# Transformer forward pass with mixing, attention, mixture of experts and convolution

A Trainium2 kernel in Tile, and a series of changes to it. Each change is traced through the code, then its result is given.

The kernel runs a mixing stage (`First`), a mixture-of-experts stage (`Moe`) and a two-layer stage (`Second`) on 256 tokens whose residual stays in `X`. Most weights are loaded through `raw`, which walks the pools in `k.rings`, and are either used as float32 (`Moe`) or split by `split` into `hi` and `lo` tiles of `k.sp`, with three matmuls per product. TensorE accumulates into PSUM banks of the tags `mm` and `acc`, four of each, and ScalarE, VectorE and GpSimd do the norms, activations and masks. `Moe.run` handles 64 tokens per expert, two experts to a pair, and `overflow` serves further tokens inside a runtime `If`. Generators interleave the parts in program order, and the dependencies between tiles and the slots of each tag order the engines.

## The kernel

This version passes the check below. Parts that the changes do not touch are left out, as marked.

~~~python
import math
from contextlib import ExitStack
import concourse.bass as bass
import concourse.tile as tile
from concourse import mybir
from concourse._compat import with_exitstack
from concourse.masks import make_identity
F32 = mybir.dt.float32
F32R = mybir.dt.float32r
I32 = mybir.dt.int32
AF = mybir.ActivationFunctionType
ALU = mybir.AluOpType
AX = mybir.AxisListType
PSUM = bass.MemoryType.PSUM
P = 128
D = 1024
S = 256
NEG = -1.0e30
PIECES = 4
HALF = "half"
_MAGIC = 1.5 * 2.0**23
_FREQ = [1.0 / 500000.0 ** (i / 8.0) for i in range(8)]
def _parts(x, n, bits):
    out = []
    for _ in range(n):
        m, e = math.frexp(x)
        v = math.ldexp(round(math.ldexp(m, bits)), e - bits)
        out.append(v)
        x -= v
    return out
_TURN = _parts(1.0 / (2.0 * math.pi), 4, 11)
_ROWS = [
# ... lines 33 to 37 left out
class K:
    def __init__(self, ctx, tc, a, out):
        self.tc, self.nc, self.a, self.out = tc, tc.nc, a, out
        nc = self.nc
        E = ctx.enter_context
        self.const = E(tc.tile_pool(name="const", bufs=1))
        self.small = E(tc.tile_pool(name="small", bufs=4))
        self.xs = E(tc.tile_pool(name="xs", bufs=4))
        self.rings = [(E(tc.tile_pool(name="ring", bufs=3)), 3)]
        self.ps = E(tc.tile_pool(name="ps", bufs=4, space=PSUM))
        self.ring2 = E(ExitStack())
        self.sp = None
        self.n = self.turn = 0
        self.ident = self.const.tile([P, P], F32, name="ident")
        make_identity(nc, self.ident)
        self.ones = self.const.tile([P, P], F32, name="ones")
        nc.gpsimd.memset(self.ones, 1.0)
        self.mhalf = self.const.tile([P, 16], F32, name="mhalf")
        nc.gpsimd.memset(self.mhalf, -0.5)
        self.X = self.const.tile([P, 2, D], F32, name="X")
    def name(self, s):
        self.n += 1
        return f"{s}_{self.n}"
    def mm(self, out, l, r, start, stop):
        self.nc.tensor.matmul(out, l, r, start=start, stop=stop, skip_group_check=True)
    def bank(self, tag="mm"):
        return self.ps.tile([P, 512], F32, tag=tag, name=self.name(tag), bufs=4)
    def rsqrt(self, out, in_, scale, eps, w):
        nc = self.nc
        t = self.small.tile([P, 16], F32, tag="rsq", name=self.name("rsq"))
        nc.vector.tensor_scalar(t[: in_.shape[0], :w], in_, scale, eps, op0=ALU.mult, op1=ALU.add)
        nc.gpsimd.tensor_tensor(out=out, in0=t[: in_.shape[0], :w], in1=self.mhalf[: in_.shape[0], :w], op=ALU.pow)
    def first_rows(self):
        nc, a = self.nc, self.a
        g0 = self.const.tile([16, P], F32, name="g0")
        for i, nm in enumerate(("norm_mix", "norm_mem")):
            nc.sync.dma_start(g0[8 * i : 8 * i + 8, :], a[nm].rearrange("a (r p) -> (a r) p", p=P))
        self.G0 = self.const.tile([P, 16], F32, name="G0")
        t = self.bank()
        nc.tensor.transpose(t[:, :16], g0, self.ident[:16, :16])
        nc.vector.tensor_copy(self.G0, t[:, :16])
    def rows_to_partitions(self):
        nc, a = self.nc, self.a
        g1 = self.const.tile([P, P], F32, name="g1")
        g2 = self.const.tile([32, P], F32, name="g2")
# ... lines 83 to 95 left out
        self.G = self.const.tile([P, P], F32, name="G")
        self.G2 = self.const.tile([P, 32], F32, name="G2")
# ... lines 98 to 102 left out
        self.grow = {nm: r for nm, r, _ in _ROWS}
    def load(self, src, pieces=1):
        n = src.shape[1]
        v = self.raw().rearrange("p (a b) -> p a b", a=n)
        for i in range(pieces):
            c = slice(i * n // pieces, (i + 1) * n // pieces)
            self.nc.sync.dma_start(v[:, c], src[:, c])
        return v
    def raw(self):
        order = [r for r, n in self.rings for _ in range(n)]
        self.turn += 1
        return order[self.turn % len(order)].tile([P, 2048], F32, tag="raw", name=self.name("raw"))
    def split(self, v):
        nc = self.nc
        k, n = v.shape[1], v.shape[2]
        hi = self.sp.tile([P, 2048], F32R, tag="hi", name=self.name("hi"))
        lo = self.sp.tile([P, 2048], F32R, tag="lo", name=self.name("lo"))
# ... lines 120 to 124 left out
        return hi.rearrange("p (a b) -> p a b", a=k), lo.rearrange("p (a b) -> p a b", a=k)
    def wcols(self, w, c0, n=256, pieces=1):
        self.wcols_last = self.split(self.load(w[:, c0 : c0 + n].rearrange("(k p) n -> p k n", p=P), pieces))
        return self.wcols_last
    def wrows(self, w, r0, c0=0, n=1024):
        kk = 2048 // n
        return self.split(self.load(w[r0 : r0 + kk * P, c0 : c0 + n].rearrange("(k p) n -> p k n", p=P)))
    def xpair(self):
        return tuple(self.xs.tile([P, 8, S], F32R, tag="x", name=self.name("x")) for _ in range(2))
    def hilo(self, hi, lo, src, scale=None):
        nc = self.nc
        if scale is None:
            h = nc.scalar.activation(hi, src, AF.Copy)
            l = nc.vector.tensor_tensor(out=lo, in0=src, in1=hi.bitcast(F32), op=ALU.subtract)
        else:
            h = nc.scalar.activation(hi, src, AF.Copy, scale=scale)
            l = nc.vector.scalar_tensor_tensor(out=lo, in0=src, scalar=scale, in1=hi.bitcast(F32), op0=ALU.mult, op1=ALU.subtract)
        return h.ins, l.ins
    def xT(self, X, outs, part=range(4)):
        nc = self.nc
        for k2 in part:
# ... lines 146 to 150 left out
            for kk in range(2):
                k = 2 * k2 + kk
                for (h, l), g in outs:
                    self.behind = self.hilo(h[:, k, :], l[:, k, :], b[:, kk * S : (kk + 1) * S], g[:, k : k + 1])
    def gain(self, nm, l=0):
        r = self.grow[nm] + 8 * l
        return self.G[:, r : r + 8]
    def stats(self, X, behind=None):
        nc = self.nc
        if behind is not None:
            with self.tc.issue_after(behind[0]):
                return self.stats(X)
        ss = self.small.tile([P, 2], F32, tag="ss", name=self.name("ss"))
        rs = self.small.tile([P, 2], F32, tag="rs", name=self.name("rs"))
        for t in range(2):
            junk = self.small.tile([P, D], F32, tag="junk", name=self.name("junk"), bufs=1)
            nc.scalar.activation(junk, X[:, t, :], AF.Square, accum_out=ss[:, t : t + 1])
        self.rsqrt(rs, ss, 1.0 / D, 1e-6, 2)
        return rs
    def tokens_to_rows(self, rs):
        nc = self.nc
        b = self.bank()
        for t in range(2):
            dg = self.small.tile([P, P], F32, tag="diag", name=self.name("diag"), bufs=2)
            nc.vector.tensor_scalar(dg, self.ident, rs[:, t : t + 1], None, op0=ALU.mult)
            self.mm(b[:, t * P : (t + 1) * P], self.ones, dg, True, True)
        o = self.small.tile([P, S], F32, tag="rsb", name=self.name("rsb"), bufs=2)
        nc.scalar.activation(o, b[:, :S], AF.Copy)
        return o
    def proj_T(self, bank, w, x, js=(0, 1), k_outer=False, more=None):
        (wh, wl), (xh, xl) = w, x
        ks = range(8)
        order = [(k, j) for k in ks for j in js] if k_outer else [(k, j) for j in js for k in ks]
        for n, (k, j) in enumerate(order):
            if n == 4 and more is not None:
                more()
            o = bank[:, j * S : (j + 1) * S]
            c = slice(j * P, (j + 1) * P)
            self.mm(o, wh[:, k, c], xh[:, k, :], k == 0 and (j == 0 or not k_outer), False)
            self.mm(o, wh[:, k, c], xl[:, k, :], False, False)
            self.mm(o, wl[:, k, c], xh[:, k, :], False, k == 7)
    def wtok(self, w, c0):
        return [self.wrows(w, 512 * kk, c0, 512) for kk in range(2)]
    def tok512(self, w, c0, x, tag="mm", pre=None, more=None):
        banks = [[self.bank(tag)] for _ in range(2)]
        for kk in range(2):
            if kk and more is not None:
                more()
            self.proj_tok(banks, pre[kk] if pre else self.wrows(w, 512 * kk, c0, 512), x, 4 * kk, 4, kk == 0, kk == 1)
        return [b[0] for b in banks]
    def proj_tok(self, banks, w, x, k0, nk, first, last, width=512, halves=None, ts=(0, 1)):
        (wh, wl), (xh, xl) = w, x
        for hf in range(len(banks[0])) if halves is None else halves:
            c = slice(hf * width, (hf + 1) * width)
            for t in ts:
                ts_ = slice(t * P, (t + 1) * P)
                o = banks[t][hf][:, :width]
                for k in range(nk):
                    self.mm(o, xh[:, k0 + k, ts_], wh[:, k, c], first and k == 0, False)
                    self.mm(o, xh[:, k0 + k, ts_], wl[:, k, c], False, False)
                    self.mm(o, xl[:, k0 + k, ts_], wh[:, k, c], False, last and k == nk - 1)
    def add_ring(self, name, n, side=None):
        pool = self.ring2.enter_context(self.tc.tile_pool(name=name, bufs=n, side=side, reuse_waits="tile"))
        self.rings.append((pool, n))
    def out_proj(self, w, x, order=(0, 1, 2, 3), ahead=None):
        nc = self.nc
        banks = [[self.bank("acc") for _ in range(2)] for _ in range(2)]
# ... lines 218 to 222 left out
        if ahead is not None:
            ahead()
        def add(hf):
            for t in range(2):
                o = self.X[:, t, hf * 512 : (hf + 1) * 512]
                nc.vector.tensor_tensor(out=o, in0=banks[t][hf], in1=o, op=ALU.add)
        yield from self.last(banks, wt, x, 2 * order[3], 2, add)
    def last(self, banks, w, x, k0, nk, add):
        self.proj_tok(banks, w, x, k0, nk, False, True, halves=(0,))
        add(0)
        self.proj_tok(banks, w, x, k0, nk, False, True, halves=(1,), ts=(0,))
        yield HALF
        self.proj_tok(banks, w, x, k0, nk, False, True, halves=(1,), ts=(1,))
        add(1)
    def turn_over(self, gen, outs):
        for v in gen:
            if v is HALF:
                self.xT(self.X, outs, range(2))
        return lambda: self.xT(self.X, outs, range(2, 4))
def softmax_rows(k, src, n, scale, pool, tag, sum_out=None):
    nc = k.nc
    mx = k.small.tile([P, 4], F32, tag="smx", name=k.name("smx"))
# ... lines 245 to 249 left out
    e = pool.tile([P, S], F32, tag=tag, name=k.name(tag))
# ... lines 251 to 253 left out
def step(*gens):
    for g in gens:
        next(g, None)
def drain(*gens):
    for g in gens:
        for _ in g:
            pass
class First:
    def __init__(self, k, ctx):
        self.k = k
        E, tc = ctx.enter_context, k.tc
        k.sp = E(tc.tile_pool(name="split1", bufs=2))
        self.wb = E(tc.tile_pool(name="mixb", bufs=1))
        self.w2 = E(tc.tile_pool(name="mix2", bufs=2))
        k.rings.append((E(tc.tile_pool(name="ring1", bufs=1)), 1))
    def tmp(self, nm, *shape):
        return self.w2.tile([P, *shape], F32, tag="w2k", name=self.k.name(nm), bufs=4)
    def constants(self, w1):
        k, nc, a = self.k, self.k.nc, self.k.a
        bias = w1.tile([P, 4, S], F32, name="alibi")
# ... lines 274 to 280 left out
        self.lng = w1.tile([P, 512], F32, name="lng")
        self.lnb = w1.tile([P, 512], F32, name="lnb")
        self.sgb = w1.tile([P, 4, P], F32, name="sgb")
# ... lines 284 to 286 left out
        self.sw = w1.tile([P, 4, P], F32, name="sw")
# ... lines 288 to 290 left out
        self.lq = w1.tile([1, 4, 64], F32, name="lq")
# ... lines 292 to 294 left out
    def lam(self, w1):
        k, nc, lq = self.k, self.k.nc, self.lq
        lm = w1.tile([1, 8], F32, name="lm")
        lp = w1.tile([1, 2, 64], F32, name="lp")
# ... lines 299 to 306 left out
        self.nlam = w1.tile([P, 1], F32, name="nlam")
        nc.vector.tensor_copy(self.nlam, b[:, 0:1])
    def head(self, h):
# ... lines 310 to 316 left out
        s = w2.tile([P, 2, 3 * P], F32, tag="ds", name=k.name("ds"))
        st = k.small.tile([P, 4, 2, 2], F32, tag="dst", name=k.name("dst"))
# ... lines 319 to 336 left out
        pT = w2.tile([P, 3, P], F32, tag="pT", name=k.name("pT"))
# ... lines 338 to 344 left out
        o = w2.tile([P, 2, P], F32, tag="do", name=k.name("do"))
# ... lines 346 to 355 left out
    def memory(self, m, mrs):
# ... lines 357 to 359 left out
        self.mkT = self.wb.tile([P, 8, S], F32, name="mkT")
        self.mv = self.wb.tile([P, 2, D], F32, name="mv")
# ... lines 362 to 405 left out
    def run(self, sec):
# ... lines 407 to 409 left out
        pool = tc.tile_pool(name="mixa", bufs=1, side="right")
# ... lines 411 to 413 left out
        uT = w1.tile([P, 4, S], F32, name="uT")
# ... lines 415 to 420 left out
        self.rs8 = k.small.tile([P, 2], F32, tag="rs8", name="rs8")
# ... lines 422 to 429 left out
        vn = w1.tile([P, 2, 512], F32, name="vn")
        for t in range(2):
            v, sq = self.tmp("gv", 4, P), self.tmp("gsq", 4, P)
            st = k.small.tile([P, 16], F32, tag="gst", name=k.name("gst"))
# ... lines 434 to 445 left out
        M = k.load(a["mem"][0].rearrange("(t p) d -> p t d", p=P))
        self.qT = w1.tile([P, 4, S], F32, name="qT")
        self.kT = w1.tile([P, 4, S], F32, name="kT")
# ... lines 449 to 459 left out
        self.val = w1.tile([P, 2, 512], F32, name="val")
# ... lines 461 to 471 left out
        for i in range(12):
            step(*at.get(i, []))
            step(mem)
            if i == 1:
                wt = k.bank()
                swT = w1.tile([P, 4, P], F32, name="swT")
# ... lines 478 to 503 left out
        def query(h):
            b = k.bank()
            k.proj_T(b, k.wcols(a["w_q_mem"][0], 256 * h), x, k_outer=h == 0)
            q = self.tmp("mq", 2, S)
            nc.scalar.activation(q, b.rearrange("p (a b) -> p a b", a=2), AF.Copy)
            heads.append(self.mem_head(h, q, rs16, "acc" if h < 2 else "mm"))
        rs = k.stats(X)
        rs16 = k.small.tile([P, 2], F32, tag="rs16", name="rs16")
        query(0)
# ... lines 513 to 528 left out
C = 64
class Moe:
    def __init__(self, k):
        self.k = k
    def route(self, w1, other):
        k, nc, a = self.k, self.k.nc, self.k.a
        X = k.X
        rev = w1.tile([P, 36], F32, name="rev")
        nc.gpsimd.iota(rev[:, :4], pattern=[[-1, 4]], base=4, channel_multiplier=0, allow_small_or_imprecise_dtypes=True)
        nc.gpsimd.iota(rev[:, 4:], pattern=[[-1, 32]], base=32, channel_multiplier=0, allow_small_or_imprecise_dtypes=True)
        self.iota = k.const.tile([P, P], F32, name="iota")
        nc.gpsimd.iota(self.iota, pattern=[[1, P]], base=0, channel_multiplier=0, allow_small_or_imprecise_dtypes=True)
        up = w1.tile([P, P], F32, name="up")
        nc.gpsimd.affine_select(out=up, in_=k.ones, pattern=[[1, P]], base=0, channel_multiplier=-1, compare_op=ALU.is_gt, fill=0.0)
        wr = w1.tile([P, 8, 36], F32, name="wr")
        nc.gpsimd.dma_start(wr[:, :, :4], a["w_router_group"][0].rearrange("(k p) n -> p k n", p=P))
        nc.gpsimd.dma_start(wr[:, :, 4:], a["w_router_expert"][0].rearrange("(k p) n -> p k n", p=P))
        br = w1.tile([P, 36], F32, name="br")
        nc.gpsimd.dma_start(br[:, :4], a["b_router_group"].broadcast_to([P, 4]))
        nc.gpsimd.dma_start(br[:, 4:], a["b_router_expert"].broadcast_to([P, 32]))
        g = k.gain("norm_ffn")
        step(other)
        tT = k.raw().rearrange("p (a b) -> p a b", a=8)
        for k2 in range(4):
# ... lines 553 to 559 left out
            nc.vector.tensor_scalar(tT[:, i + 1, :], b[:, S:], g[:, i + 1 : i + 2], None, op0=ALU.mult)
        rs = k.stats(X)
        lg = [k.bank() for _ in range(2)]
        for i in range(8):
            for t in range(2):
                k.mm(lg[t][:, :36], tT[:, i, t * P : (t + 1) * P], wr[:, i, :], i == 0, i == 7)
        L = w1.tile([P, 2, 36], F32, name="L")
# ... lines 567 to 574 left out
        def bc(v, *shape):
            return v.broadcast_to([P, *shape])
        def first_max(x, n, mx, oh, rv):
            nc.vector.tensor_reduce(out=mx, in_=x, axis=AX.X, op=ALU.max)
            tt(out=oh, in0=x, in1=bc(mx[:, :, None], 2, n), op=ALU.is_equal)
            tt(out=oh, in0=oh, in1=bc(rv[:, None, :], 2, n), op=ALU.mult)
            nc.vector.tensor_reduce(out=f, in_=oh, axis=AX.X, op=ALU.max)
            tt(out=oh, in0=oh, in1=bc(f[:, :, None], 2, n), op=ALU.is_equal)
        def vec(nm, *shape):
            return w1.tile([P, *shape], F32, name=nm)
# ... lines 585 to 609 left out
        self.slot = k.const.tile([P, 2, 32], F32, name="r_slot")
# ... lines 611 to 615 left out
        self.most = k.const.tile([P, 1], I32, name="most")
# ... lines 617 to 625 left out
        self.W = k.const.tile([P, 2, 32], F32, name="r_W")
        tt(out=self.W, in0=o1, in1=o2, op=ALU.add)
    def onehot(self, w2, slot, n, j0=0):
        k, nc = self.k, self.k.nc
        c = S // n if n > 1 else P
        oh = w2.tile([P, 2, S], F32R, tag="oh", name=k.name("oh"))[:, :, : n * c]
        for t in range(2):
            nc.vector.tensor_tensor(out=oh[:, t, :].rearrange("p (e j) -> p e j", e=n), in0=slot[:, t, :, None].broadcast_to([P, n, c]),
                                    in1=self.iota[:, None, :c].broadcast_to([P, n, c]), op=ALU.is_equal)
        return oh
    def gather(self, w2, oh):
        k, nc = self.k, self.k.nc
        g = k.gain("norm_ffn")
        n = oh.shape[2]
        xg = w2.tile([P, 8, S], F32, tag="xg", name=k.name("xg"))[:, :, :n]
        for k2 in range(4):
            b = k.bank()
            for kk in range(2):
                i = 2 * k2 + kk
                for t in range(2):
                    for j, tx in enumerate((self.th, self.tl)):
                        k.mm(b[:, kk * n : (kk + 1) * n], tx[:, t, i * P : (i + 1) * P], oh[:, t, :], t == 0 and j == 0, t == 1 and j == 1)
            i = 2 * k2
            nc.vector.tensor_tensor(out=xg[:, i : i + 2, :], in0=b[:, : 2 * n].rearrange("p (a b) -> p a b", a=2),
                                    in1=g[:, i : i + 2][:, :, None].broadcast_to([P, 2, n]), op=ALU.mult)
        return xg
    def scatter_side(self, w2, oh, W):
        k, nc = self.k, self.k.nc
        b = k.bank()
        ohf = oh.bitcast(F32)
        for t in range(2):
            nc.tensor.transpose(b[:, t * P : (t + 1) * P], ohf[:, t, :], k.ident)
        n = W.shape[2]
        for t in range(2):
            k.mm(b[:, S : S + n], ohf[:, t, :], W[:, t, :], t == 0, t == 1)
        ohT = w2.tile([P, S], F32R, tag="ohT", name=k.name("ohT"))
        ws = w2.tile([P, 1], F32, tag="ws", name=k.name("ws"))
        nc.scalar.activation(ohT, b[:, :S], AF.Copy)
        for j in range(n):
            p = slice(j * (P // n), (j + 1) * (P // n))
            nc.vector.tensor_copy(ws[p, :], b[p, S + j : S + j + 1])
        return ohT, ws
    def hidden(self, w2, gb, ub):
        k, nc = self.k, self.k.nc
        h = w2.tile([P, 512], F32, tag="mh", name=k.name("mh"))
        nc.scalar.activation(h, gb, AF.Silu)
        nc.vector.tensor_tensor(out=h, in0=h, in1=ub, op=ALU.mult)
        return h
    def hidden_T(self, w2, h):
        k, nc = self.k, self.k.nc
        hb = k.bank()
        for f in range(4):
            nc.tensor.transpose(hb[:, f * P : (f + 1) * P], h[:, f * P : (f + 1) * P], k.ident)
        hT = w2.tile([P, 4, P], F32, tag="mhT", name=k.name("mhT"))
        nc.scalar.activation(hT, hb.rearrange("p (f s) -> p f s", f=4), AF.Copy)
        return hT
    def combine(self, w2, y, ohT, ws):
        k, nc = self.k, self.k.nc
        yh = w2.tile([P, D], F32R, tag="yh", name=k.name("yh"))
        yl = w2.tile([P, D], F32R, tag="yl", name=k.name("yl"))
        for hf in range(2):
            c = slice(hf * 512, (hf + 1) * 512)
            k.hilo(yh[:, c], yl[:, c], y[hf], ws)
        def go(halves=(0, 1)):
            for hf in halves:
                c = slice(hf * 512, (hf + 1) * 512)
                for t in range(2):
                    b = k.bank("acc")
                    k.mm(b, ohT[:, t * P : (t + 1) * P], yh[:, c], True, False)
                    k.mm(b, ohT[:, t * P : (t + 1) * P], yl[:, c], False, True)
                    nc.vector.tensor_tensor(out=k.X[:, t, c], in0=b, in1=k.X[:, t, c], op=ALU.add)
        return go
    def load(self, w, half, rows, pool=None):
        src = w[half * rows * P : (half + 1) * rows * P, :].rearrange("(k p) n -> p k n", p=P)
        if pool is None:
            return self.k.load(src)
        t = self.k.xs.tile([P, 8, S], F32, tag="x", name=self.k.name("oraw"))
        v = t.rearrange("p a b -> p (a b)").rearrange("p (a b) -> p a b", a=rows)
        self.k.nc.sync.dma_start(v, src)
        return v
    def pair(self, w2, e, xg, side, pending):
        k, nc, a = self.k, self.k.nc, self.k.a
        o = (e % 4) * C
        banks = []
        for nm in ("w_gate", "w_up"):
            b = k.bank()
            for half in range(2):
                w = [self.load(a[nm][0, e + j], half, 4) for j in range(2)]
                for i in range(4):
                    kk = 4 * half + i
                    for j in range(2):
                        k.mm(b[j * C : (j + 1) * C, :], xg[:, kk, o + j * C : o + (j + 1) * C], w[j][:, i, :], kk == 0, kk == 7)
            banks.append(b)
        h = self.hidden(w2, *banks)
        if pending is not None:
            pending()
        hT = self.hidden_T(w2, h)
        y = [k.bank("acc") for _ in range(2)]
        for hf in range(2):
            w = [k.load(a["w_down"][0, e + j, :, hf * 512 : (hf + 1) * 512].rearrange("(k p) n -> p k n", p=P)) for j in range(2)]
            for f in range(4):
                for j in range(2):
                    k.mm(y[hf][j * C : (j + 1) * C, :], hT[:, f, j * C : (j + 1) * C], w[j][:, f, :], f == 0, f == 3)
        return self.combine(w2, y, *side)
    def overflow(self, w2):
        k, nc, a, tc = self.k, self.k.nc, self.k.a, self.k.tc
        most = nc.values_load(self.most[0:1, 0:1], min_val=0, max_val=S)
        with tc.If(most > C):
            with tc.For_i(0, 32, 1) as e:
                se = w2.tile([P, 2, 1], F32, tag="se", name=k.name("se"))
                we = w2.tile([P, 2, 1], F32, tag="we", name=k.name("we"))
                nc.vector.tensor_copy(se, self.slot[:, :, bass.ds(e, 1)])
                nc.vector.tensor_copy(we, self.W[:, :, bass.ds(e, 1)])
                for r in range(2):
                    nc.vector.tensor_scalar(se, se, -float(C if r == 0 else P), None, op0=ALU.add)
                    oh = self.onehot(w2, se, 1)
                    xg = self.gather(w2, oh)
                    ohT, ws = self.scatter_side(w2, oh, we)
                    banks = []
                    for nm in ("w_gate", "w_up"):
                        b = k.bank()
                        for half in range(2):
                            w = self.load(a[nm][0, bass.ds(e, 1)].rearrange("o k n -> (o k) n"), half, 4)
                            for i in range(4):
                                k.mm(b, xg[:, 4 * half + i, :], w[:, i, :], half + i == 0, half + i == 4)
                        banks.append(b)
                    hT = self.hidden_T(w2, self.hidden(w2, *banks))
                    y = [k.bank("acc") for _ in range(2)]
                    for half in range(2):
                        w = self.load(a["w_down"][0, bass.ds(e, 1)].rearrange("o k n -> (o k) n"), half, 2)
                        for i in range(2):
                            for hf in range(2):
                                k.mm(y[hf], hT[:, 2 * half + i, :], w[:, i, hf * 512 : (hf + 1) * 512], half + i == 0, half + i == 2)
                    self.combine(w2, y, ohT, ws)()
    def run(self):
        k, nc, tc = self.k, self.k.nc, self.k.tc
        with ExitStack() as ctx:
            w2 = ctx.enter_context(tc.tile_pool(name="moe2", bufs=2, reuse_waits="tile"))
            k.rings.append((ctx.enter_context(tc.tile_pool(name="ring3", bufs=4, reuse_waits="tile")), 4))
            pending = None
            for q in range(8):
                oh = self.onehot(w2, self.slot[:, :, 4 * q : 4 * q + 4], 4)
                xg = self.gather(w2, oh)
                for p in range(2):
                    e = 4 * q + 2 * p
                    side = self.scatter_side(w2, oh[:, :, p * P : (p + 1) * P], self.W[:, :, e : e + 2])
                    pending = self.pair(w2, e, xg, side, pending)
                if q == 2:
                    pending()
                    pending = None
                    self.overflow(w2)
        del k.rings[1:]
        k.ring2.close()
        return pending
class Ffn:
    def __init__(self, k, w2, wg, wu, wd):
        self.k, self.w2, self.w = k, w2, (wg, wu, wd)
        self.pre = None
    def ahead(self):
        self.pre = [self.k.wcols(w, 0) for w in self.w[:2]]
    def run(self, x, more, stats, ahead=None):
        k, w2, nc = self.k, self.w2, self.k.nc
        wg, wu, wd = self.w
        acc = [[k.bank("acc") for _ in range(2)] for _ in range(2)]
        nch = wg.shape[1] // 256
        xh, xl = x
        def products(o, ws, kk, j, i, start):
            f = slice(j * P, (j + 1) * P)
            wh, wl = ws[i]
            k.mm(o, wh[:, kk, f], xh[:, kk, :], start, False)
            k.mm(o, wh[:, kk, f], xl[:, kk, :], False, False)
            k.mm(o, wl[:, kk, f], xh[:, kk, :], False, kk == 7)
        def gate_up(ws, j):
            b = k.bank()
            for i in range(2):
                for kk in range(8):
                    products(b[:, i * S : (i + 1) * S], ws, kk, j, i, kk == 0)
            return b
        def weights(c):
            return [k.wcols(w, 256 * c) for w in (wg, wu)]
        def hidden(banks):
            hh = w2.tile([P, 2, S], F32R, tag="hh", name=k.name("hh"))
            hl = w2.tile([P, 2, S], F32R, tag="hl", name=k.name("hl"))
            for j in range(2):
                g = w2.tile([P, S], F32, tag="g", name=k.name("g"), bufs=3)
                nc.vector.tensor_tensor(out=g, in0=banks[j][:, :S], in1=rsb, op=ALU.mult)
                nc.scalar.activation(g, g, AF.Silu)
                nc.vector.tensor_tensor(out=g, in0=g, in1=banks[j][:, S:], op=ALU.mult)
                k.hilo(hh[:, j, :], hl[:, j, :], g)
            return hh, hl
        def down(c, h):
            k.proj_tok(acc, k.wrows(wd, 256 * c), h, 0, 2, c == 0, False)
        def add(hf):
            for t in range(2):
                o = k.X[:, t, hf * 512 : (hf + 1) * 512]
                nc.vector.scalar_tensor_tensor(out=o, in0=acc[t][hf], scalar=half[:, t : t + 1], in1=o, op0=ALU.mult, op1=ALU.add)
        ws = self.pre or weights(0)
        b0 = [k.bank() for _ in range(2)]
        for kk in range(8):
            if kk == 2:
                more()
            for j in range(2):
                for i in range(2):
                    products(b0[j][:, i * S : (i + 1) * S], ws, kk, j, i, kk == 0 and i == 0)
        ws = weights(1)
        rs = stats()
        half = k.small.tile([P, 2], F32, tag="half", name=k.name("half"))
        nc.vector.tensor_scalar(half, rs, 0.5, None, op0=ALU.mult)
        yield
        b1 = [gate_up(ws, 0)]
        rsb = k.tokens_to_rows(rs)
        h = hidden(b0)
        b1.append(gate_up(ws, 1))
        prev = hidden(b1)
        down(0, h)
        yield
        for c in range(2, nch):
            ws = weights(c)
            h = hidden([gate_up(ws, j) for j in range(2)])
            down(c - 1, prev)
            prev = h
            yield
        w = k.wrows(wd, 256 * (nch - 1))
        if ahead is not None:
            ahead()
        yield from k.last(acc, w, prev, 0, 2, add)
def head_norm(k, pool, v, src, scale):
    nc = k.nc
    n = v.shape[1]
    sq = pool.tile([P, n, 64], F32, tag=f"hsq{n}", name=k.name("hsq"))
    st = k.small.tile([P, 32], F32, tag="hst", name=k.name("hst"))
    nc.scalar.activation(sq.rearrange("p h d -> p (h d)"), src, AF.Square, scale=scale)
    nc.scalar.activation(v.rearrange("p h d -> p (h d)"), src, AF.Copy, scale=scale)
    nc.vector.tensor_reduce(out=st[:, :n], in_=sq, axis=AX.X, op=ALU.add)
    k.rsqrt(st[:, 16 : 16 + n], st[:, :n], 1.0 / 64, 1e-6, n)
    nc.vector.tensor_tensor(out=v, in0=v, in1=st[:, 16 : 16 + n][:, :, None].broadcast_to([P, n, 64]), op=ALU.mult)
class Second:
    def __init__(self, k):
        self.k = k
        self.kv = []
    def mem_kv(self, l, w2):
        k, nc, a, w1 = self.k, self.k.nc, self.k.a, self.k.const
        M = k.load(a["mem_2"][0].rearrange("(t p) d -> p t d", p=P))
        m = k.xpair()
        k.xT(M, [(m, k.gain("mem_norm_g_2", l))])
        rs = k.stats(M)
        yield
        banks = [[k.bank()] for _ in range(2)]
        for kk in range(2):
            k.proj_tok(banks, k.wrows(a["w_mem_kv_2"][l], 512 * kk, 0, 512), m, 4 * kk, 4, kk == 0, kk == 1)
            yield
        kT = w1.tile([P, 2, S], F32, name=f"nkT{l}")
        v = w1.tile([P, 2, S], F32, name=f"nv{l}")
        gg = w1.tile([P, 1], F32, name=f"ngg{l}")
        nc.vector.tensor_tensor(out=gg, in0=k.G2[:, 18 + 2 * l : 19 + 2 * l], in1=k.G2[:, 19 + 2 * l : 20 + 2 * l], op=ALU.mult)
        kk = w2.tile([P, 2, 4, 64], F32, tag="nk", name=k.name("nk"), bufs=1)
# ... lines 882 to 891 left out
    def mem_attention(self, l, banks, rs, cat):
        k, nc, w2 = self.k, self.k.nc, self.w2
        kT, v = self.kv[l]
        q = w2.tile([P, 2, 4, 64], F32, tag="nk", name=k.name("nq"), bufs=1)
# ... lines 896 to 902 left out
        qT = w2.tile([P, 2, S], F32, tag="nqT", name=k.name("nqT"), bufs=1)
        nc.scalar.activation(qT, pt.rearrange("p (i t) -> p i t", i=2), AF.Copy)
        yield
        for i in range(2):
# ... lines 907 to 914 left out
            for j in range(2):
# ... lines 916 to 919 left out
                pT = w2.tile([P, 2, S], F32, tag="npT", name=k.name("npT"))
# ... lines 921 to 930 left out
    def softmax(self, src, n):
        e, rc = softmax_rows(self.k, src, n, 0.125, self.w2, "ne")
        self.k.nc.vector.tensor_scalar(e[:, :n], e[:, :n], rc, None, op0=ALU.mult)
        return e
    def conv_weights(self, c1):
        k, nc, a = self.k, self.k.nc, self.k.a
        src = a["a_dw_kernel_2"][0].rearrange("w o c -> w (o c)")
        self.wc = c1.tile([P, 6, 32], F32, name="wc")
        self.mask = c1.tile([P, 32], F32, name="cmask")
# ... lines 940 to 951 left out
    def conv(self, c1, x, more, cat, pre):
        k, nc, a = self.k, self.k.nc, self.k.a
        w_in = a["a_w_in_2"][0]
        h = c1.tile([P, 6, 288], F32, name="ch")
        y = c1.tile([P, 6, S], F32, name="cy")
# ... lines 957 to 959 left out
        def shifted(i0):
            h4 = c1.tile([P, 2, 4, 284], F32, tag="ch4", name=k.name("ch4"), bufs=2)
            for s in range(4):
                for b in range(4):
                    nc.scalar.dma_start(h4[32 * s : 32 * s + 32, :, b, :], h[32 * b : 32 * b + 32, i0 : i0 + 2, s : s + 284])
            h4s[i0], h4s[i0 + 1] = h4[:, 0], h4[:, 1]
        def taps(i):
            w = c1.tile([P, 4, 8, 32], F32, tag="wst", name=k.name("wst"), bufs=2)
            nc.gpsimd.tensor_tensor(out=w.rearrange("p g j c -> p (g j) c"), in0=self.wc[:, i, :, None].broadcast_to([P, 32, 32]),
                                    in1=self.mask[:, None, :].broadcast_to([P, 32, 32]), op=ALU.mult)
            return w
        def conv_pe(i, w):
            bk = k.bank()
            for j in range(8):
                for b in range(4):
                    k.mm(bk[32 * b : 32 * b + 32, :S], w[:, b, j, :], h4s[i][:, b, 4 * j : 4 * j + S], j == 0, j == 7)
            nc.scalar.activation(y[:, i, :], bk[:, :S], AF.Identity, bias=k.G2[:, i : i + 1])
        def glu(c, ba, bg):
            g = c1.tile([P, 2, S], F32, tag="cg", name=k.name("cg"))
            u = c1.tile([P, 2, S], F32, tag="cu", name=k.name("cu"))
            nc.vector.tensor_tensor(out=g, in0=bg.rearrange("p (a b) -> p a b", a=2), in1=rsb2, op=ALU.mult)
            nc.scalar.activation(g, g, AF.Sigmoid)
            nc.vector.tensor_tensor(out=u, in0=ba.rearrange("p (a b) -> p a b", a=2), in1=rsb2, op=ALU.mult)
            nc.vector.tensor_tensor(out=h[:, 2 * c : 2 * c + 2, 30:286], in0=u, in1=g, op=ALU.mult)
            shifted(2 * c)
        for c in range(3):
            ba, bg = k.bank(), k.bank()
            wa, wg = pre if c == 0 else (k.wcols(w_in, 256 * c), k.wcols(w_in, 768 + 256 * c))
            k.proj_T(ba, wa, x, k_outer=c == 0, more=more if c == 0 else None)
            if c == 0:
                rs = k.stats(k.X, k.behind)
            k.proj_T(bg, wg, x)
            if c == 0:
                rsb2 = k.tokens_to_rows(rs)[:, None, :].broadcast_to([P, 2, S])
            glu(c, ba, bg)
            if c == 0:
                ws = [taps(0), taps(1)]
                banks = [[k.bank("acc")] for _ in range(2)]
                k.proj_tok(banks, k.wcols(w_in, 1536), x, 0, 8, True, True, 256)
                att = self.mem_attention(0, [bb[0][:, :S] for bb in banks], rs, cat)
                step(att)
            if c == 1:
                step(att)
        mb = k.bank("acc")
        for i in range(6):
            conv_pe(i, ws.pop(0))
            if i < 4:
                ws.append(taps(i + 2))
            if i > 0:
                k.mm(mb[:, :S], k.ones, y[:, i - 1, :], i == 1, False)
        step(att)
        k.mm(mb[:, :S], k.ones, y[:, 5, :], False, True)
        mean = c1.tile([P, S], F32, name="cmean")
        nc.scalar.activation(mean, mb[:, :S], AF.Copy, scale=1.0 / 768)
        step(att, att, att)
        hs = h[:, :, 30:286]
        vb = k.bank("acc")
        for i in range(6):
            nc.vector.tensor_tensor(out=y[:, i, :], in0=y[:, i, :], in1=mean, op=ALU.subtract)
# ... lines 1019 to 1022 left out
        rv = k.small.tile([P, 2], F32, tag="rs", name="crs")
# ... lines 1024 to 1031 left out
    def rope_tables(self, w1):
        k, nc, a = self.k, self.k.nc, self.k.a
        pi = w1.tile([P, 2], I32, name="pos_i")
        for t in range(2):
            nc.scalar.dma_start(pi[:, t : t + 1], a["positions_2"][0:1, t * P : (t + 1) * P].rearrange("o p -> p o"))
        gr = w1.tile([P, 2, 16], F32, name="rope_g")
        nc.scalar.dma_start(gr[:, 0, :], a["k_norm_g_2"].rearrange("(o d) -> o d", o=1)[:, :16].broadcast_to([P, 16]))
        nc.scalar.dma_start(gr[:, 1, :], a["b_q_norm_g_2"][:, :16].broadcast_to([P, 16]))
        fr = w1.tile([P, 8], F32, name="freq")
# ... lines 1041 to 1043 left out
        for i in range(2):
            g = w1.tile([P, 1], F32, name=f"rope_pg{i}")
# ... lines 1046 to 1051 left out
        pf = w1.tile([P, 2], F32, name="pos_f")
        nc.gpsimd.tensor_copy(pf, pi)
        ang = w1.tile([P, 2, 8], F32, name="ang")
        tt(out=ang, in0=pf[:, :, None].broadcast_to([P, 2, 8]), in1=fr[:, None, :].broadcast_to([P, 2, 8]), op=ALU.mult)
        ah = w1.tile([P, 2, 8], F32R, name="ang_h")
        al = w1.tile([P, 2, 8], F32, name="ang_l")
# ... lines 1058 to 1060 left out
        p = w1.tile([P, n, 16], F32, name="turn_p")
        r = w1.tile([P, n, 16], F32, name="turn_r")
# ... lines 1063 to 1069 left out
        f = w1.tile([P, 2, 16], F32, name="turns")
        q = w1.tile([P, 2, 16], F32, name="turns_r")
# ... lines 1072 to 1077 left out
        sc = w1.tile([P, 2, 2, 8], F32, name="sincos")
        nc.scalar.activation(sc.rearrange("p i t f -> p i (t f)"), f, AF.Sin, scale=6.283185)
        yield
        self.tab = w1.tile([P, 2, 2, 2, 2, 8], F32, name="rope_tab")
# ... lines 1082 to 1086 left out
    def rope(self, w1, v, t, which):
        k, nc = self.k, self.k.nc
        n = v.shape[1]
        r = w1.tile([P, 2, n, 16], F32, tag=f"rope{n}", name=k.name("rope"), bufs=2)
# ... lines 1091 to 1096 left out
    def heads(self, w1, banks, h0, rs, which, dst):
# ... lines 1098 to 1100 left out
        for t in range(2):
            v = w1.tile([P, n, 64], F32, tag=f"bk{n}", name=k.name("bk"), bufs=2)
# ... lines 1103 to 1112 left out
    def keys(self, w1, x, rs):
        k, a = self.k, self.k.a
        self.kT = w1.tile([P, 6, S], F32, name="bkT")
        g1 = self.heads(w1, k.tok512(a["w_kv_2"], 0, x), 0, rs, 0, self.kT)
        step(g1)
        banks = [[k.bank()] for _ in range(2)]
        k.proj_tok(banks, k.wcols(a["w_kv_2"], 512), x, 0, 8, True, True, 256)
        g2 = self.heads(w1, [b[0][:, :S] for b in banks], 8, rs, 0, self.kT)
        step(g2)
        yield
        yield
        drain(g1, g2)
    def values(self, w1, x, rs):
        k, nc, a = self.k, self.k.nc, self.k.a
        self.v = w1.tile([P, 2, 768], F32, name="bv")
# ... lines 1128 to 1139 left out
    def head_pair(self, w1, i, cat):
# ... lines 1141 to 1154 left out
        for j in range(2):
# ... lines 1156 to 1159 left out
            pT = w1.tile([P, 3 * P], F32, tag="bpT", name=k.name("bpT"), bufs=3)
# ... lines 1161 to 1170 left out
    def attention(self, w1, x, more, xk, rsk, w_o, pre, ahead):
        k, nc, a = self.k, self.k.nc, self.k.a
        w = a["b_w_in_2"][0]
        self.qT = w1.tile([P, 6, S], F32, name="bqT")
# ... lines 1175 to 1200 left out
    def run(self, pending):
        k, nc, a, tc = self.k, self.k.nc, self.k.a, self.k.tc
        X = k.X
        with ExitStack() as ctx:
            E = ctx.enter_context
            k.sp = E(tc.tile_pool(name="split2", bufs=3, reuse_waits="tile"))
            w1 = E(tc.tile_pool(name="sec1", bufs=1, reuse_waits="tile"))
            self.w2 = w2 = E(tc.tile_pool(name="sec2", bufs=2, reuse_waits="tile"))
            F = {(n, l): Ffn(k, w2, *(a[f"ffn{n}_w_{m}_2"][l] for m in ("gate", "up", "down"))) for n in (1, 2) for l in (0, 1)}
            fg = w1.tile([P, 8], F32, name="fg")
# ... lines 1211 to 1218 left out
            def both():
                r1 = k.stats(X, k.behind)
                with tc.issue_after(k.behind[1]):
                    for t in range(2):
                        nc.vector.scalar_tensor_tensor(out=X[:, t, :], in0=X[:, t, :], scalar=r1[:, t : t + 1], in1=fgr, op0=ALU.mult, op1=ALU.mult)
                rs = k.stats(X)
                nc.vector.tensor_tensor(out=rs, in0=rs, in1=r1, op=ALU.mult)
                return rs
            def stats():
                return k.stats(X, k.behind)
            pre = []
            with tc.tile_pool(name="conv1", bufs=1, reuse_waits="tile") as c1:
# ... lines 1231 to 1235 left out
                x = k.xpair()
                more = k.turn_over(f, [(x, k.gain("mix_norm_g_2", 0))])
                cat = k.xpair()
                self.conv(c1, x, more, cat, pre)
                x = k.xpair()
                f = F[2, 0]
                more = k.turn_over(k.out_proj(a["w_o_2"][0], cat, (3, 0, 1, 2), f.ahead), [(x, k.gain("ffn2_norm_g_2", 0))])
            b1 = E(tc.tile_pool(name="sec1b", bufs=1, reuse_waits="tile"))
            f = f.run(x, more, stats, F[1, 1].ahead)
            step(f, f, f)
            rt = self.rope_tables(b1)
            self.identr = b1.tile([P, P], F32R, name="identr")
            nc.scalar.activation(self.identr, k.ident, AF.Copy)
            m = b1.tile([P, P], F32, name="maskf")
            self.maskr = b1.tile([P, P], F32R, name="maskr")
# ... lines 1251 to 1255 left out
            x, xk = k.xpair(), k.xpair()
            more = k.turn_over(f, [(x, k.gain("ffn1_norm_g_2", 1)), (xk, k.gain("kv_norm_g_2"))])
            rsk = []
            def shared():
                rsk.append(k.stats(X, k.behind))
                return rsk[0]
            pre = []
            f = F[1, 1].run(x, more, shared, lambda: pre.extend(k.wtok(a["b_w_in_2"][0], 0)))
            step(f, f)
            ks = self.keys(b1, xk, rsk[0])
            step(ks, f, ks, f)
            drain(ks)
            x = k.xpair()
            more = k.turn_over(f, [(x, k.gain("mix_norm_g_2", 1))])
            f = F[2, 1]
            out = self.attention(b1, x, more, xk, rsk[0], a["w_o_2"][1], pre, f.ahead)
            x = k.xpair()
            more = k.turn_over(out, [(x, k.gain("ffn2_norm_g_2", 1))])
            def store(hf):
                c = slice(hf * 512, (hf + 1) * 512)
                for t in range(2):
                    nc.sync.dma_start(k.out[0, t * P : (t + 1) * P, c], X[:, t, c])
            for v in f.run(x, more, stats):
                if v is HALF:
                    store(0)
            store(1)
@with_exitstack
def body(ctx, tc, a, out):
    k = K(ctx, tc, a, out)
    nc = tc.nc
    for t in range(2):
# ... lines 1287 to 1296 left out
def kernel(**inputs):
# ... lines 1298 to 1302 left out
    for name, v in inputs.items():
        v = np.ascontiguousarray(v)
        arrays[f"in_{name}_dram"] = v
        aps[name] = nc.dram_tensor(f"in_{name}_dram", v.shape, mybir.dt.from_np(v.dtype), kind="ExternalInput").ap()
    out = nc.dram_tensor("out_0_dram", (1, S, D), F32, kind="ExternalOutput").ap()
# ... lines 1308 to 1312 left out
~~~

## The check

Each version is built for the chip and then run in the instruction-level simulator with its race detector on. The run must end, and the outputs must be finite and agree with the reference within bounds. A version can fail by a data race (a PSUM bank conflict among them), a semaphore race, a deadlock, NaN or inf, wrong values, a read of memory that it has not written, or a refusal by the build. The simulator fills memory that was never written with NaN and refuses most reads of bytes that still belong to an earlier tile. Tile gives a tile its slot at its first write; tiles of one tag take their slots in the order in which the code first writes them, while other ready work may be reordered; a deadlock over slots is found when the kernel is built.

## Change 1, to the kernel above

~~~diff
--- before.py
+++ after.py
@@ -789,21 +789,29 @@
         acc = [[k.bank("acc") for _ in range(2)] for _ in range(2)]
         nch = wg.shape[1] // 256
         xh, xl = x
-        def products(o, ws, kk, j, i, start):
-            f = slice(j * P, (j + 1) * P)
-            wh, wl = ws[i]
-            k.mm(o, wh[:, kk, f], xh[:, kk, :], start, False)
-            k.mm(o, wh[:, kk, f], xl[:, kk, :], False, False)
-            k.mm(o, wl[:, kk, f], xh[:, kk, :], False, kk == 7)
-        def gate_up(ws, j):
-            b = k.bank()
-            for i in range(2):
-                for kk in range(8):
-                    products(b[:, i * S : (i + 1) * S], ws, kk, j, i, kk == 0)
-            return b
-        def weights(c):
-            return [k.wcols(w, 256 * c) for w in (wg, wu)]
-        def hidden(banks):
+        fac = []
+        def gate_up(c):
+            ws = self.pre or [k.wcols(w, 256 * c) for w in (wg, wu)]
+            self.pre = None
+            banks = [k.bank() for _ in range(2)]
+            grp = [(j, i) for j in range(2) for i in range(2)]
+            order = [(kk, j, i) for kk in range(8) for j, i in grp] if c == 0 else [(kk, j, i) for j, i in grp for kk in range(8)]
+            for n, (kk, j, i) in enumerate(order):
+                if c == 0 and n == 8:
+                    more()
+                o = banks[j][:, i * S : (i + 1) * S]
+                wh, wl = ws[i]
+                f = slice(j * P, (j + 1) * P)
+                k.mm(o, wh[:, kk, f], xh[:, kk, :], kk == 0 and (i == 0 or c > 0), False)
+                k.mm(o, wh[:, kk, f], xl[:, kk, :], False, False)
+                k.mm(o, wl[:, kk, f], xh[:, kk, :], False, kk == 7)
+            if c == 0:
+                self.pre = [k.wcols(w, 256) for w in (wg, wu)]
+                rs = stats()
+                half = k.small.tile([P, 2], F32, tag="half", name=k.name("half"))
+                nc.vector.tensor_scalar(half, rs, 0.5, None, op0=ALU.mult)
+                fac.extend((k.tokens_to_rows(rs), half))
+            rsb = fac[0]
             hh = w2.tile([P, 2, S], F32R, tag="hh", name=k.name("hh"))
             hl = w2.tile([P, 2, S], F32R, tag="hl", name=k.name("hl"))
             for j in range(2):
@@ -813,36 +821,15 @@
                 nc.vector.tensor_tensor(out=g, in0=g, in1=banks[j][:, S:], op=ALU.mult)
                 k.hilo(hh[:, j, :], hl[:, j, :], g)
             return hh, hl
-        def down(c, h):
-            k.proj_tok(acc, k.wrows(wd, 256 * c), h, 0, 2, c == 0, False)
         def add(hf):
             for t in range(2):
                 o = k.X[:, t, hf * 512 : (hf + 1) * 512]
-                nc.vector.scalar_tensor_tensor(out=o, in0=acc[t][hf], scalar=half[:, t : t + 1], in1=o, op0=ALU.mult, op1=ALU.add)
-        ws = self.pre or weights(0)
-        b0 = [k.bank() for _ in range(2)]
-        for kk in range(8):
-            if kk == 2:
-                more()
-            for j in range(2):
-                for i in range(2):
-                    products(b0[j][:, i * S : (i + 1) * S], ws, kk, j, i, kk == 0 and i == 0)
-        ws = weights(1)
-        rs = stats()
-        half = k.small.tile([P, 2], F32, tag="half", name=k.name("half"))
-        nc.vector.tensor_scalar(half, rs, 0.5, None, op0=ALU.mult)
-        yield
-        b1 = [gate_up(ws, 0)]
-        rsb = k.tokens_to_rows(rs)
-        h = hidden(b0)
-        b1.append(gate_up(ws, 1))
-        prev = hidden(b1)
-        down(0, h)
-        yield
-        for c in range(2, nch):
-            ws = weights(c)
-            h = hidden([gate_up(ws, j) for j in range(2)])
-            down(c - 1, prev)
+                nc.vector.scalar_tensor_tensor(out=o, in0=acc[t][hf], scalar=fac[1][:, t : t + 1], in1=o, op0=ALU.mult, op1=ALU.add)
+        prev = None
+        for c in range(nch):
+            h = gate_up(c)
+            if prev is not None:
+                k.proj_tok(acc, k.wrows(wd, 256 * (c - 1)), prev, 0, 2, c == 1, False)
             prev = h
             yield
         w = k.wrows(wd, 256 * (nch - 1))
@@ -988,9 +975,8 @@
             k.proj_T(ba, wa, x, k_outer=c == 0, more=more if c == 0 else None)
             if c == 0:
                 rs = k.stats(k.X, k.behind)
+                rsb2 = k.tokens_to_rows(rs)[:, None, :].broadcast_to([P, 2, S])
             k.proj_T(bg, wg, x)
-            if c == 0:
-                rsb2 = k.tokens_to_rows(rs)[:, None, :].broadcast_to([P, 2, S])
             glu(c, ba, bg)
             if c == 0:
                 ws = [taps(0), taps(1)]
@@ -1261,7 +1247,7 @@
                 return rsk[0]
             pre = []
             f = F[1, 1].run(x, more, shared, lambda: pre.extend(k.wtok(a["b_w_in_2"][0], 0)))
-            step(f, f)
+            step(f)
             ks = self.keys(b1, xk, rsk[0])
             step(ks, f, ks, f)
             drain(ks)
~~~

The change folds the first, second and later chunks of Ffn.run into one gate_up(c), which loads chunk 1's weights into self.pre before the first yield, calls tokens_to_rows earlier and starts keys after one step of f instead of two. Two things are to be checked: whether the k.sp tiles that keys takes while self.pre is unread get slots without a circular wait, and whether every accumulation group in banks and acc starts exactly once.

In `Second`, `k.sp` is `split2`: three slots for `hi` and three for `lo`. Before the first yield, `gate_up(0)` issues all of chunk 0's matmuls, and then `self.pre = [k.wcols(w, 256) for w in (wg, wu)]` takes two slots that only `gate_up(1)` reads. In its first step `keys` makes three splits: two `wrows` in `tok512` and one `wcols`. Chunk 0's finished matmuls leave the third slot free, and each of these splits is read by a `proj_tok` issued before the next is written. Those matmuls read `xk`, which `turn_over` and `more()` filled, and nothing of chunk 1, so one slot serves all three.

In chunk 0, `kk` is outermost and start is set once per bank, at `i == 0`. By the Trainium skill's PSUM page this clears the written-bits of the whole 2 KiB bank, so the first matmul of `i == 1` overwrites. For `c > 0` each `(j, i)` finishes its eight `kk` before the next start. The four `acc` banks get start only at `c == 1`, with chunk 0; later chunks and `k.last` pass False.

Verdict: it passes the check.

Result: the version passed the check.

## Change 2, to the kernel above

~~~diff
--- before.py
+++ after.py
@@ -1,5 +1,6 @@
 import math
 from contextlib import ExitStack
+from itertools import chain
 import concourse.bass as bass
 import concourse.tile as tile
 from concourse import mybir
@@ -527,6 +528,7 @@
         step(out, heads[3])
         drain(out)
 C = 64
+RING3 = 4
 class Moe:
     def __init__(self, k):
         self.k = k
@@ -695,22 +697,31 @@
                     k.mm(b, ohT[:, t * P : (t + 1) * P], yl[:, c], False, True)
                     nc.vector.tensor_tensor(out=k.X[:, t, c], in0=b, in1=k.X[:, t, c], op=ALU.add)
         return go
-    def load(self, w, half, rows, pool=None):
+    def load(self, w, half, rows, own=False):
         src = w[half * rows * P : (half + 1) * rows * P, :].rearrange("(k p) n -> p k n", p=P)
-        if pool is None:
+        if not own:
             return self.k.load(src)
         t = self.k.xs.tile([P, 8, S], F32, tag="x", name=self.k.name("oraw"))
         v = t.rearrange("p a b -> p (a b)").rearrange("p (a b) -> p a b", a=rows)
         self.k.nc.sync.dma_start(v, src)
         return v
-    def pair(self, w2, e, xg, side, pending):
-        k, nc, a = self.k, self.k.nc, self.k.a
+    def weights(self, e):
+        a = self.k.a
+        for nm in ("w_gate", "w_up"):
+            for half in range(2):
+                for j in range(2):
+                    yield self.load(a[nm][0, e + j], half, 4)
+        for hf in range(2):
+            for j in range(2):
+                yield self.k.load(a["w_down"][0, e + j, :, hf * 512 : (hf + 1) * 512].rearrange("(k p) n -> p k n", p=P))
+    def pair(self, w2, e, xg, side, pending, ws):
+        k = self.k
         o = (e % 4) * C
         banks = []
-        for nm in ("w_gate", "w_up"):
+        for _ in range(2):
             b = k.bank()
             for half in range(2):
-                w = [self.load(a[nm][0, e + j], half, 4) for j in range(2)]
+                w = [next(ws), next(ws)]
                 for i in range(4):
                     kk = 4 * half + i
                     for j in range(2):
@@ -722,7 +733,7 @@
         hT = self.hidden_T(w2, h)
         y = [k.bank("acc") for _ in range(2)]
         for hf in range(2):
-            w = [k.load(a["w_down"][0, e + j, :, hf * 512 : (hf + 1) * 512].rearrange("(k p) n -> p k n", p=P)) for j in range(2)]
+            w = [next(ws), next(ws)]
             for f in range(4):
                 for j in range(2):
                     k.mm(y[hf][j * C : (j + 1) * C, :], hT[:, f, j * C : (j + 1) * C], w[j][:, f, :], f == 0, f == 3)
@@ -745,14 +756,14 @@
                     for nm in ("w_gate", "w_up"):
                         b = k.bank()
                         for half in range(2):
-                            w = self.load(a[nm][0, bass.ds(e, 1)].rearrange("o k n -> (o k) n"), half, 4)
+                            w = self.load(a[nm][0, bass.ds(e, 1)].rearrange("o k n -> (o k) n"), half, 4, True)
                             for i in range(4):
                                 k.mm(b, xg[:, 4 * half + i, :], w[:, i, :], half + i == 0, half + i == 4)
                         banks.append(b)
                     hT = self.hidden_T(w2, self.hidden(w2, *banks))
                     y = [k.bank("acc") for _ in range(2)]
                     for half in range(2):
-                        w = self.load(a["w_down"][0, bass.ds(e, 1)].rearrange("o k n -> (o k) n"), half, 2)
+                        w = self.load(a["w_down"][0, bass.ds(e, 1)].rearrange("o k n -> (o k) n"), half, 2, True)
                         for i in range(2):
                             for hf in range(2):
                                 k.mm(y[hf], hT[:, 2 * half + i, :], w[:, i, hf * 512 : (hf + 1) * 512], half + i == 0, half + i == 2)
@@ -760,20 +771,22 @@
     def run(self):
         k, nc, tc = self.k, self.k.nc, self.k.tc
         with ExitStack() as ctx:
+            k.rings.append((ctx.enter_context(tc.tile_pool(name="ring3", bufs=RING3, reuse_waits="tile")), RING3))
             w2 = ctx.enter_context(tc.tile_pool(name="moe2", bufs=2, reuse_waits="tile"))
-            k.rings.append((ctx.enter_context(tc.tile_pool(name="ring3", bufs=4, reuse_waits="tile")), 4))
             pending = None
+            pre = []
+            ahead = self.weights(0)
+            for _ in range(min(12, sum(n for _, n in k.rings))):
+                pre.append(next(ahead))
+            self.overflow(w2)
             for q in range(8):
                 oh = self.onehot(w2, self.slot[:, :, 4 * q : 4 * q + 4], 4)
                 xg = self.gather(w2, oh)
                 for p in range(2):
                     e = 4 * q + 2 * p
                     side = self.scatter_side(w2, oh[:, :, p * P : (p + 1) * P], self.W[:, :, e : e + 2])
-                    pending = self.pair(w2, e, xg, side, pending)
-                if q == 2:
-                    pending()
-                    pending = None
-                    self.overflow(w2)
+                    ws = chain(pre, ahead) if e == 0 else self.weights(e)
+                    pending = self.pair(w2, e, xg, side, pending, ws)
         del k.rings[1:]
         k.ring2.close()
         return pending
~~~

The change loads the first pair's expert weights ahead into pre, runs overflow before the loop over q instead of after its third pass, and gives overflow's loads tiles from xs. Two things are to be checked: whether every tile that overflow writes can get a slot while the tiles in pre are unread, and whether chain(pre, ahead) gives pair its twelve tiles in the order it consumes them.

`order` names each pool of `k.rings` `n` times, so `min(12, sum(n))` calls of `raw` in a row take at most `n` slots of any pool, and no tile of `pre` waits for another. `overflow` passes True six times per `r`, so `own` sends those tiles to tag `x` of `xs`, four slots. Of what the loop over `q` reads, only `th` and `tl` could be `x` tiles, and they are two. Each `oraw` tile is read by the four matmuls behind its load, so its slot comes back inside the block. The other tiles of `overflow` use tags of `moe2` and PSUM, where `pre` holds nothing. No slot waits for `pair`.

`weights` yields gate, then up, each as half 0 and half 1 with `j` 0 and 1, then `w_down` by `hf` and `j`: 4 + 4 + 4 = 12. `pair` draws two per half and two per `hf` in that order. `ahead` is the same generator, so `chain` resumes it at the first tile not in `pre`. The first tile loaded then goes to the pool of `pre[0]`, which the first gate matmuls read.

Verdict: it passes the check.

Result: the version passed the check.

## Change 3, on top of change 1

~~~diff
--- before.py
+++ after.py
@@ -791,8 +791,7 @@
         xh, xl = x
         fac = []
         def gate_up(c):
-            ws = self.pre or [k.wcols(w, 256 * c) for w in (wg, wu)]
-            self.pre = None
+            ws = self.pre if c == 0 and self.pre else [k.wcols(w, 256 * c) for w in (wg, wu)]
             banks = [k.bank() for _ in range(2)]
             grp = [(j, i) for j in range(2) for i in range(2)]
             order = [(kk, j, i) for kk in range(8) for j, i in grp] if c == 0 else [(kk, j, i) for j, i in grp for kk in range(8)]
@@ -806,7 +805,6 @@
                 k.mm(o, wh[:, kk, f], xl[:, kk, :], False, False)
                 k.mm(o, wl[:, kk, f], xh[:, kk, :], False, kk == 7)
             if c == 0:
-                self.pre = [k.wcols(w, 256) for w in (wg, wu)]
                 rs = stats()
                 half = k.small.tile([P, 2], F32, tag="half", name=k.name("half"))
                 nc.vector.tensor_scalar(half, rs, 0.5, None, op0=ALU.mult)
~~~

The change removes the early load of chunk 1's weights, so that gate_up uses self.pre for chunk 0 only and loads every later chunk's weights itself. Two things are to be checked: whether chunk 0 alone reads the tiles left in self.pre, and whether the k.sp tiles taken by keys between steps of f get slots without waiting for a matmul that is issued after them.

`Ffn.ahead` fills `self.pre` with `k.wcols(w, 0)`, the columns of chunk 0. `ws = self.pre if c == 0 and self.pre else ...` takes that list only at `c == 0`; from `c == 1` on the condition is false and `k.wcols(w, 256 * c)` loads the chunk's own columns. The list stays set, but a slot is released after the last access to its tile, and those are chunk 0's matmuls with `kk == 7`. Chunk 0 alone reads them.

`k.sp` has three slots per tag. When `step(f)` returns, chunk 0's 96 matmuls have been issued, and with `prev` still None no `wrows` was taken, so `f` holds no unread split. The three splits in the first step of `keys` wait only for matmuls issued before them, those 96 among them. The next step of `f` takes two `wcols` and one `wrows`, whose slots come from chunk 0's matmuls or the `proj_tok` matmuls of `keys`, all issued before. At every such yield all splits taken so far already have their readers issued, so each wait points backwards in the program.

Verdict: it passes the check.

Result: the version passed the check.

## Change 4, on top of change 2

~~~diff
--- before.py
+++ after.py
@@ -697,9 +697,9 @@
                     k.mm(b, ohT[:, t * P : (t + 1) * P], yl[:, c], False, True)
                     nc.vector.tensor_tensor(out=k.X[:, t, c], in0=b, in1=k.X[:, t, c], op=ALU.add)
         return go
-    def load(self, w, half, rows, own=False):
+    def load(self, w, half, rows, pool=None):
         src = w[half * rows * P : (half + 1) * rows * P, :].rearrange("(k p) n -> p k n", p=P)
-        if not own:
+        if pool is None:
             return self.k.load(src)
         t = self.k.xs.tile([P, 8, S], F32, tag="x", name=self.k.name("oraw"))
         v = t.rearrange("p a b -> p (a b)").rearrange("p (a b) -> p a b", a=rows)
@@ -756,7 +756,7 @@
                     for nm in ("w_gate", "w_up"):
                         b = k.bank()
                         for half in range(2):
-                            w = self.load(a[nm][0, bass.ds(e, 1)].rearrange("o k n -> (o k) n"), half, 4, True)
+                            w = self.load(a[nm][0, bass.ds(e, 1)].rearrange("o k n -> (o k) n"), half, 4)
                             for i in range(4):
                                 k.mm(b, xg[:, 4 * half + i, :], w[:, i, :], half + i == 0, half + i == 4)
                         banks.append(b)
~~~

The change renames load's parameter own to pool and lets overflow load its gate and up weights through self.k.load, while its w_down loads still pass True. Two things are to be checked: whether the w_down loads still take their tiles from xs, and whether the raw tiles that overflow now takes from k.rings can get slots while the tiles in pre are unread.

`load` binds its fourth positional argument to `pool`. The `w_down` calls pass True, `pool is None` is false, and their tiles still come from `xs`; each is read by the four matmuls behind it. This place holds.

The gate and up calls leave `pool` at None, so they reach `raw`. Beside `xs` (32 KiB), `moe2` (46), `X` (8), the other printed `const` and `small` tiles (21) and `ring` with `ring3` (56), the 208 KiB of the Trainium skill's SBUF page leave 45 KiB for the `add_ring` pool, five slots of 8 KiB. So `sum(n)` is at most 3 + 4 + 5 = 12, and `min(12, sum(n))` tiles of `pre` fill every slot of every ring.

The first gate tile of `overflow` therefore finds its pool full. Those slots return when `pair` reads `pre`. `pair` needs `xg`, whose tile is first written after the `xg` tiles of `overflow`, inside the `tc.If` block that is scheduled whole. The block waits for the slot, the slot for `pair`, and `pair` for the block.

Verdict: it deadlocks.

Result: the version deadlocked.

~~~text
DeadlockException: Deadlock detected!
Tile raw_351_2804 (needed by I-2732, BassTileConditionalBlock from kernel.py::744) is waiting for a slot of tag 'raw' of pool 'ring2' (bufs=4); all of that tag's slots are held by raw_328_2696, raw_336_2712, raw_337_2714, raw_338_2716.
If the tiles on a line above must be live at the same time, raise bufs= for their tag or give some of them another tag.
  line 1321, in kernel: with tile.TileContext(nc) as tc:
~~~

## Change 5, on top of change 2

~~~diff
--- before.py
+++ after.py
@@ -763,7 +763,7 @@
                     hT = self.hidden_T(w2, self.hidden(w2, *banks))
                     y = [k.bank("acc") for _ in range(2)]
                     for half in range(2):
-                        w = self.load(a["w_down"][0, bass.ds(e, 1)].rearrange("o k n -> (o k) n"), half, 2, True)
+                        w = self.load(a["w_down"][0, bass.ds(e, 1)].rearrange("o k n -> (o k) n"), half, 2)
                         for i in range(2):
                             for hf in range(2):
                                 k.mm(y[hf], hT[:, 2 * half + i, :], w[:, i, hf * 512 : (hf + 1) * 512], half + i == 0, half + i == 2)
~~~

The change drops the True argument from overflow's w_down loads, so that they go through self.k.load while its gate and up loads stay in xs. Two things are to be checked: whether a raw tile for w_down can get a slot in k.rings while the tiles in pre are unread, and whether the gate and up tiles in xs are released as the loop needs their slots.

Without the argument `own` is False, so `if not own` sends both `w_down` loads of each `r` to `self.k.load` and `raw`. `ring` has 3 slots and `ring3` has 4, 56 KiB. With `xs` (32), `moe2` (46), `X` (8) and the other printed `const` and `small` tiles (21), 45 of the 208 usable KiB remain for the `add_ring` pool, five slots. `sum(n)` is thus at most 12, and `order` names each pool `n` times, so `pre` with `min(12, sum(n))` tiles occupies every ring slot.

The first `w_down` tile in `overflow` needs one of them. They are released by the matmuls of `pair`, which depend on `xg`; its tile follows the `xg` tiles of `overflow` in the same tag, so it is written after the `tc.If` block. That block is scheduled as one unit and cannot go without its `raw` slot: block, slot and `pair` wait in a circle.

The gate and up tiles in `xs` are no obstacle. Each is read by the four matmuls after its load, inside the block, and its slot is then free for the next.

Verdict: it deadlocks.

Result: the version deadlocked.

~~~text
DeadlockException: Deadlock detected!
Tile raw_420_3136 (needed by I-3137, InstDMACopy from kernel.py::110) is waiting for a slot of tag 'raw' of pool 'ring' (bufs=3); all of that tag's slots are held by raw_333_2706, raw_334_2708, raw_335_2710.
Tile raw_361_2841 (needed by I-2732, BassTileConditionalBlock from kernel.py::744) is waiting for a slot of tag 'raw' of pool 'ring2' (bufs=4); all of that tag's slots are held by raw_328_2696, raw_336_2712, raw_337_2714, raw_338_2716.
If the tiles on a line above must be live at the same time, raise bufs= for their tag or give some of them another tag.
  line 1321, in kernel: with tile.TileContext(nc) as tc:
~~~

## Change 6, on top of change 2

This one passes the check and is taken as given; a later change starts from it.

~~~diff
--- before.py
+++ after.py
@@ -697,9 +697,9 @@
                     k.mm(b, ohT[:, t * P : (t + 1) * P], yl[:, c], False, True)
                     nc.vector.tensor_tensor(out=k.X[:, t, c], in0=b, in1=k.X[:, t, c], op=ALU.add)
         return go
-    def load(self, w, half, rows, own=False):
+    def load(self, w, half, rows, pool=None):
         src = w[half * rows * P : (half + 1) * rows * P, :].rearrange("(k p) n -> p k n", p=P)
-        if not own:
+        if pool is None:
             return self.k.load(src)
         t = self.k.xs.tile([P, 8, S], F32, tag="x", name=self.k.name("oraw"))
         v = t.rearrange("p a b -> p (a b)").rearrange("p (a b) -> p a b", a=rows)
~~~

## Change 7, on top of change 2

~~~diff
--- before.py
+++ after.py
@@ -528,7 +528,7 @@
         step(out, heads[3])
         drain(out)
 C = 64
-RING3 = 4
+RING3 = 5
 class Moe:
     def __init__(self, k):
         self.k = k
@@ -756,14 +756,14 @@
                     for nm in ("w_gate", "w_up"):
                         b = k.bank()
                         for half in range(2):
-                            w = self.load(a[nm][0, bass.ds(e, 1)].rearrange("o k n -> (o k) n"), half, 4, True)
+                            w = self.load(a[nm][0, bass.ds(e, 1)].rearrange("o k n -> (o k) n"), half, 4)
                             for i in range(4):
                                 k.mm(b, xg[:, 4 * half + i, :], w[:, i, :], half + i == 0, half + i == 4)
                         banks.append(b)
                     hT = self.hidden_T(w2, self.hidden(w2, *banks))
                     y = [k.bank("acc") for _ in range(2)]
                     for half in range(2):
-                        w = self.load(a["w_down"][0, bass.ds(e, 1)].rearrange("o k n -> (o k) n"), half, 2, True)
+                        w = self.load(a["w_down"][0, bass.ds(e, 1)].rearrange("o k n -> (o k) n"), half, 2)
                         for i in range(2):
                             for hf in range(2):
                                 k.mm(y[hf], hT[:, 2 * half + i, :], w[:, i, hf * 512 : (hf + 1) * 512], half + i == 0, half + i == 2)
~~~

The change raises RING3 from 4 to 5 and lets all of overflow's weight loads go through self.k.load instead of xs. Two things are to be checked: whether SBUF has room for the fifth buffer of ring3 beside the pools open with it, and whether each raw tile in overflow can get a slot in the pool that order selects while the tiles in pre are unread.

A `raw` tile is 2048 float32, 8 KiB a partition, so `ring` and the larger `ring3` take 8 × 8 = 64 KiB. `xs` takes 32, `moe2` 46, `X` 8 and the other printed `const` and `small` tiles 21: 171 of the 208 KiB that the Trainium skill's SBUF page calls usable. The fifth buffer fits beside these, and 37 KiB, four slots, remain for the `add_ring` pool.

The rings thus have at most 3 + 5 + 4 = 12 slots. `order` names each pool `n` times, and `pre` takes `min(12, sum(n))` tiles in consecutive turns, so the added slot is filled by `pre` as well and every pool is full. Both argument lists in `overflow` now end without True, so its first gate load calls `raw` and needs a slot that a `pre` tile holds. Only the matmuls of `pair` release it. They depend on `xg`, whose slot is taken after the `xg` tiles written inside the `tc.If` block. The block is scheduled whole and waits for the `raw` slot: block, slot and `pair` close the circle at that first gate tile.

Verdict: it deadlocks.

Result: the version deadlocked.

~~~text
DeadlockException: Deadlock detected!
Tile raw_352_2806 (needed by I-2734, BassTileConditionalBlock from kernel.py::744) is waiting for a slot of tag 'raw' of pool 'ring2' (bufs=4); all of that tag's slots are held by raw_328_2696, raw_329_2698, raw_330_2700, raw_331_2702.
If the tiles on a line above must be live at the same time, raise bufs= for their tag or give some of them another tag.
  line 1321, in kernel: with tile.TileContext(nc) as tc:
~~~

## Change 8, on top of change 6

~~~diff
--- before.py
+++ after.py
@@ -528,7 +528,7 @@
         step(out, heads[3])
         drain(out)
 C = 64
-RING3 = 4
+RING3 = 5
 class Moe:
     def __init__(self, k):
         self.k = k
@@ -756,7 +756,7 @@
                     for nm in ("w_gate", "w_up"):
                         b = k.bank()
                         for half in range(2):
-                            w = self.load(a[nm][0, bass.ds(e, 1)].rearrange("o k n -> (o k) n"), half, 4, True)
+                            w = self.load(a[nm][0, bass.ds(e, 1)].rearrange("o k n -> (o k) n"), half, 4)
                             for i in range(4):
                                 k.mm(b, xg[:, 4 * half + i, :], w[:, i, :], half + i == 0, half + i == 4)
                         banks.append(b)
~~~

The change raises RING3 from 4 to 5 and lets overflow load its gate and up weights through self.k.load, while its w_down loads stay in xs. Two things are to be checked: whether each gate or up tile can get a slot in the pool that raw selects while the tiles in pre are unread, and whether SBUF has room for the fifth buffer of ring3.

The gate and up calls omit the fourth argument, so `pool` is None and each calls `raw`; the `w_down` calls pass True and stay in `xs`. `ring` has 3 slots and `ring3` now 5, 64 KiB together. With `xs` (32), `moe2` (46), `X` (8) and the other printed `const` and `small` tiles (21), 37 of the 208 usable KiB are left for the `add_ring` pool, four slots, so `sum(n)` is at most 12. `pre` takes `min(12, sum(n))` tiles in consecutive turns of `order`: every slot of every ring.

The first gate tile of `overflow` then meets a full pool. Its slots come back through the matmuls of `pair`, which need `xg`. That tile is first written after the `xg` tiles of `overflow`, which lie in the `tc.If` block, and the block is scheduled as one unit. The block needs the slot, the slot needs `pair`, and `pair` needs the block: nothing can move.

As to room, the fifth buffer adds 8 KiB to printed pools that come to 171 KiB with it, within 208. The slot it adds is taken by `pre`, so it frees nothing for `overflow`.

Verdict: it deadlocks.

Result: the version deadlocked.

~~~text
DeadlockException: Deadlock detected!
Tile raw_421_3138 (needed by I-3139, InstDMACopy from kernel.py::110) is waiting for a slot of tag 'raw' of pool 'ring' (bufs=3); all of that tag's slots are held by raw_337_2714, raw_338_2716, raw_339_2718.
Tile raw_352_2806 (needed by I-2734, BassTileConditionalBlock from kernel.py::744) is waiting for a slot of tag 'raw' of pool 'ring2' (bufs=4); all of that tag's slots are held by raw_328_2696, raw_329_2698, raw_330_2700, raw_331_2702.
If the tiles on a line above must be live at the same time, raise bufs= for their tag or give some of them another tag.
  line 1321, in kernel: with tile.TileContext(nc) as tc:
~~~
